# A change to a kernel

A Trainium2 kernel in Tile. Each change is traced through the code before it is run; then its result is given, and at the end why.

## The inputs

From the reference program:

~~~python
D_MODEL = 1024
BATCH = 1
SEQ = 1024
DEPTH = 2
CTX_LEN = 256
GRID_W = 64
HEAD_DIM = 64
N_HEADS = D_MODEL // HEAD_DIM
CONV_CH = D_MODEL // 2
FOURIER_CH = D_MODEL // 2
FOURIER_GROUP = 64
CONV_WIDTH = 3
WIN_ROWS = 8
WIN_COLS = 16
D_FF = 4 * D_MODEL
N_MOD = 6
EPS = 1e-6
kernel_name = "hybrid_conv_fourier_natten_dit_trunk"
_drawn_inputs = setup_inputs
def setup_inputs(seed: int = 0) -> dict:
    key = jax.random.key(seed)
    ks = jax.random.split(key, 20)
    n_even = (DEPTH + 1) // 2
    n_odd = DEPTH // 2
    f32 = jnp.float32
    def nrm(k, shape, s):
        return jax.random.normal(k, shape, f32) * s
    return {
        "x": nrm(ks[0], (BATCH, SEQ, D_MODEL), 1.0),
        "c": nrm(ks[1], (BATCH, D_MODEL), 1.0),
        "ctx": nrm(ks[2], (BATCH, CTX_LEN, D_MODEL), 1.0),
        "c_ctx": nrm(ks[3], (D_MODEL,), 1.0),
        "ada_w": nrm(ks[4], (DEPTH, D_MODEL, N_MOD * D_MODEL), 0.5 * D_MODEL ** -0.5),
        "ada_b": nrm(ks[5], (DEPTH, N_MOD * D_MODEL), 0.02),
        "norm_mix_g": 1.0 + nrm(ks[6], (DEPTH, D_MODEL), 0.02),
        "norm_mlp_g": 1.0 + nrm(ks[7], (DEPTH, D_MODEL), 0.02),
        "mlp_w1": nrm(ks[8], (DEPTH, D_MODEL, D_FF), D_MODEL ** -0.5),
        "mlp_w2": nrm(ks[9], (DEPTH, D_FF, D_MODEL), D_FF ** -0.5),
        "ab_w_in": nrm(ks[10], (n_even, D_MODEL, 3 * CONV_CH + FOURIER_CH), D_MODEL ** -0.5),
        "ab_conv_w": nrm(ks[11], (n_even, CONV_WIDTH, CONV_CH), CONV_WIDTH ** -0.5),
        "ab_w_out": nrm(ks[12], (n_even, CONV_CH + FOURIER_CH, D_MODEL), (CONV_CH + FOURIER_CH) ** -0.5),
        "na_w_qkv": nrm(ks[13], (n_odd, D_MODEL, 3 * N_HEADS * HEAD_DIM), D_MODEL ** -0.5),
        "na_q_g": 1.0 + nrm(ks[14], (n_odd, HEAD_DIM), 0.02),
        "na_k_g": 1.0 + nrm(ks[15], (n_odd, HEAD_DIM), 0.02),
        "na_rpb": nrm(ks[16], (n_odd, N_HEADS, 2 * WIN_ROWS - 1, 2 * WIN_COLS - 1), 0.1),
        "na_w_out": nrm(ks[17], (n_odd, N_HEADS * HEAD_DIM, D_MODEL), (N_HEADS * HEAD_DIM) ** -0.5),
    }
def setup_inputs(seed=0):
    import zlib
    import numpy as np
    out = dict(_drawn_inputs(seed))
    spreads = {}
    factors = {'ctx': 25.504,
     'norm_mix_g': 5.741,
     'norm_mlp_g': 36.92,
     'na_q_g': 200.0,
     'na_k_g': 200.0,
     'na_rpb': 200.0,
     'c_ctx': 8.0,
     'na_w_qkv': 8.0,
     'na_w_out': 8.0}
    for name, (base, spread) in spreads.items():
        noise = np.random.default_rng([zlib.crc32(name.encode()), seed]).standard_normal(out[name].shape)
        drawn = base * np.exp(spread * noise) if base else spread * noise
        out[name] = __import__('jax').numpy.asarray(drawn.astype(out[name].dtype))
    for name, factor in factors.items():
        out[name] = (out[name] * factor).astype(out[name].dtype)
    return out
~~~

## The kernel

This version passes the check below. Parts that the changes do not touch are left out, as marked.

~~~python
from contextlib import ExitStack
import concourse.bass as bass
import concourse.tile as tile
from concourse import mybir
from concourse.masks import make_identity
from concourse._compat import with_exitstack
F32 = mybir.dt.float32
F32R = mybir.dt.float32r
BF16 = mybir.dt.bfloat16
AF = mybir.ActivationFunctionType
ALU = mybir.AluOpType
AX = mybir.AxisListType
PSUM = bass.MemoryType.PSUM
DRAM = bass.MemoryType.DRAM
P = 128
D = 1024
DT = 8
NLAT = 1024
NCTX = 256
NTOK = NLAT + NCTX
EPS = 1e-6
CHUNKS = [(0, 512, 0), (512, 512, 0), (1024, 256, 1)]
BIG = -1.0e38
def rev(ap2d, hi, lo):
    if lo == 0:
        return ap2d[:, hi::-1]
    return ap2d[:, hi:lo - 1:-1]
@with_exitstack
def trunk(ctx: ExitStack, tc, x_t, cx_t, vecs, cc, ada, ada_t, w_in, w_out_2, w_out_4, mlp_w1, mlp_w2, w_qkv, na_w_out_2, na_w_out_4, bias_pad,
          dft_lat, dft_ctx, dft_ch, att_mask, out):
    nc = tc.nc
    PE, ACT, DVE, POOL, SP = nc.tensor, nc.scalar, nc.vector, nc.gpsimd, nc.sync
    pp = ctx.enter_context(tc.tile_pool(name="pp", bufs=1))
    wp = ctx.enter_context(tc.tile_pool(name="wp", bufs=4))
    psp = ctx.enter_context(tc.tile_pool(name="psp", bufs=8, space=PSUM))
    dr = ctx.enter_context(tc.tile_pool(name="dr", bufs=1, space=DRAM))
    def bank():
        return psp.tile([P, 512], F32, tag="ps", name="ps")
    waiting = []
    fillers = []
    def after(n, fn):
        waiting.append([n, fn])
    def tick(fill=0):
        for w in waiting:
            w[0] -= 1
        while waiting and min(w[0] for w in waiting) <= 0:
            k = min(range(len(waiting)), key=lambda a: waiting[a][0])
            waiting.pop(k)[1]()
        for _ in range(fill):
            if fillers:
                fillers.pop(0)()
    def flush():
        while waiting or fillers:
            tick(1)
    ident = pp.tile([P, P], F32, name="ident")
    make_identity(nc, ident)
    ones = pp.tile([P, P], F32, name="ones")
    POOL.memset(ones, 1.0)
    def transpose(dst, src, rows=P):
        PE.transpose(dst, src, ident[:rows, :rows])
    vec = pp.tile([P, 160], F32, name="vec")
    SP.dma_start(vec, vecs)
    def ada_bias(l):
        return vec[:, 48 * l:48 * l + 48]
    def gain(which, l):
        return vec[:, 96 + 16 * which + 8 * l:96 + 16 * which + 8 * l + 8]
    def conv_tap(w, j):
        return vec[:, 144 + 4 * w + j:144 + 4 * w + j + 1]
    mods = [pp.tile([P, 48, 2], F32, name=f"mods{l}") for l in range(2)]
    gtile = [[pp.tile([P, DT, 2], F32, name=f"g{l}{k}") for k in range(2)] for l in range(2)]
    ctx5 = ExitStack()
    bp = ctx5.enter_context(tc.tile_pool(name="bigp", bufs=1))
    x_all = [(pp if i < 2 else bp).tile([P, DT, w], F32, name=f"xT{i}") for i, (_, w, _) in enumerate(CHUNKS)]
    xT = [[x_all[i][:, d, :] for i in range(3)] for d in range(DT)]
    slot, ntmp = [NTOK], [4]
    def big(name, dt=F32R):
        return bp.tile([P, slot[0]], dt, tag="big", name=name, bufs=24)
    def tmp(dt=F32):
        return bp.tile([P, 512], dt, tag="tmp", name="tmp", bufs=ntmp[0])
    def keep():
        return bp.tile([P, 512], F32, tag="ny", name="ny", bufs=3)
    cond, th = tmp()[:, 0:16], tmp()[:, 0:16]
    ACT.activation(th, vec[:, 128:144], AF.Tanh, scale=0.5)
    DVE.scalar_tensor_tensor(out=cond, in0=th, scalar=1.0, in1=vec[:, 128:144], op0=ALU.add, op1=ALU.mult)
    ACT.activation(th[:, 0:1], ones[:, 0:1], AF.Abs_reciprocal_sqrt)
    condT = bp.tile([P, DT, 32], F32, tag="ny", name="condT", bufs=3)
    POOL.memset(condT, 0.0)
    for s in range(2):
        DVE.tensor_scalar(out=condT[:, :, s], in0=cond[:, 8 * s:8 * s + 8], scalar1=0.5, scalar2=None, op0=ALU.mult)
    cond_d = dr.tile([2, D], F32, name="cond_d")
    row, rth = tmp()[0:16, 0:P], tmp()[0:16, 0:P]
    SP.dma_start(row, cc)
    ACT.activation(rth, row, AF.Tanh, scale=0.5)
    DVE.scalar_tensor_tensor(out=rth, in0=rth, scalar=1.0, in1=row, op0=ALU.add, op1=ALU.mult)
    DVE.tensor_scalar(out=rth, in0=rth, scalar1=0.5, scalar2=None, op0=ALU.mult)
    SP.dma_start(cond_d.rearrange("s (k p) -> (s k) p", p=P), rth)
    qk_gain = pp.tile([P, 2], F32, name="qk_gain")
    DVE.tensor_scalar(out=qk_gain[:, 0:1], in0=vec[:, 156:157], scalar1=0.125, scalar2=None, op0=ALU.mult)
    DVE.tensor_copy(qk_gain[:, 1:2], vec[:, 157:158])
    ada_next, ada_raw = [], []
    def ada_issue():
        l, m, kq, dh = ada_next.pop(0)
        raw = wp.tile([P, D], F32, tag="wraw", name="raw", bufs=3)
        SP.dma_start(raw, ada_t[l, m, kq, dh])
        ada_raw.append((l, m, kq, dh, raw))
    def ada_half(m, hf):
        raws = []
        for q in range(4):
            raw = big("araw", F32)[:, 0:D]
            SP.dma_start(raw.rearrange("p (k n) -> p k n", k=2),
                         ada[m, 2 * q:2 * q + 2, :, 512 * hf:512 * hf + 512].rearrange("k p n -> p k n"))
            raws.append(raw)
        def products():
            pa = bank()
            for kt in range(DT):
                for j in range(4):
                    o = 512 * (kt % 2) + j * P
                    PE.matmul(pa[32 * j:32 * j + 32, 0:P], lhsT=condT[:, kt, :], rhs=raws[kt // 2][:, o:o + P],
                              start=(kt == 0), stop=(kt == DT - 1), skip_group_check=True)
            sb = tmp()
            ACT.copy(sb[:, 0:P], pa[:, 0:P])
            pt = bank()
            transpose(pt[:, 0:P], sb[:, 0:P])
            o = 8 * m + 4 * hf
            DVE.tensor_tensor(
                out=mods[0][:, o:o + 4, :], in0=pt[:, 0:P].rearrange("p (j s) -> p j s", s=32)[:, :, 0:2],
                in1=ada_bias(0)[:, o:o + 4].unsqueeze(2).broadcast_to([P, 4, 2]), op=ALU.add)
            if m == 1:
                make_gain(0, 0, 4 * hf, 4 * hf + 4)
        return products
    def make_gain(l, k, d0=0, d1=DT):
        DVE.scalar_tensor_tensor(
            out=gtile[l][k][:, d0:d1, :], in0=mods[l][:, 24 * k + 8 + d0:24 * k + 8 + d1, :], scalar=1.0,
            in1=gain(k, l)[:, d0:d1].unsqueeze(2).broadcast_to([P, d1 - d0, 2]), op0=ALU.add, op1=ALU.mult)
    cond_b = bp.tile([P, 2, 256], F32, name="cond_b")
    junk = bp.tile([P, 256], BF16, name="junk")
    parts = bp.tile([P, 4, DT, 2], F32, name="parts")
    in_cond = []
    def ada_cond(kq):
        if in_cond != [kq]:
            in_cond[:] = [kq]
            SP.dma_start(cond_b, cond_d[:, kq * 256:kq * 256 + 256].unsqueeze(0).broadcast_to([P, 2, 256]))
    def ada_step():
        l, m, kq, dh, raw = ada_raw.pop(0)
        for d in range(4):
            for s in range(2):
                DVE.tensor_tensor_reduce(out=junk, in0=raw[:, d * 256:d * 256 + 256], in1=cond_b[:, s, :], op0=ALU.mult,
                                         op1=ALU.add, scale=1.0, scalar=0.0, accum_out=parts[:, kq, 4 * dh + d, s:s + 1])
        if ada_raw:
            ada_cond(ada_raw[0][2])
        if (kq, dh) == ada_last(m):
            mm = mods[l][:, 8 * m:8 * m + 8, :]
            DVE.tensor_tensor(out=parts[:, 0:2], in0=parts[:, 0:2], in1=parts[:, 2:4], op=ALU.add)
            DVE.tensor_tensor(out=mm, in0=parts[:, 0], in1=parts[:, 1], op=ALU.add)
            DVE.tensor_tensor(out=mm, in0=mm, in1=ada_bias(l)[:, 8 * m:8 * m + 8].unsqueeze(2).broadcast_to([P, DT, 2]), op=ALU.add)
            if m % 3 == 1:
                make_gain(l, m // 3)
    def ada_order(m):
        return [(kq, dh) for kq in (range(4) if m % 2 == 0 else range(3, -1, -1)) for dh in range(2)]
    def ada_last(m):
        return ada_order(m)[-1]
    def ada_filler():
        if ada_raw:
            ada_step()
        if ada_next:
            ada_issue()
            if len(ada_raw) == 1:
                ada_cond(ada_raw[0][2])
    def split_act(dst_hi, dst_lo, src, lo_eng):
        ACT.copy(dst_hi, src)
        lo_eng.tensor_tensor(out=dst_lo, in0=src, in1=dst_hi.bitcast(F32), op=ALU.subtract)
    def pieces(src, n):
        raw = wp.tile([P, D], F32, tag="wraw", bufs=3, name="raw")
        SP.dma_start(raw[:, 0:512 * n], src)
        ws = []
        for i in range(n):
            w = wp.tile([P, 1024], F32R, tag="wsp", name="wsp")
            split_act(w[:, 0:512], w[:, 512:1024], raw[:, 512 * i:512 * i + 512], POOL)
            ws.append(w)
        return ws
    plan = []
    ready = []
    def plan_dense(w, ms):
        plan.append([(w[m], 2) for m in ms])
    def plan_partial(w):
        for m in range(w.shape[0]):
            plan.append([(w[m], 1)])
    def ahead(live):
        while plan and live + sum(len(u) for u in ready) + sum(n for _, n in plan[0]) <= 4:
            ready.append([w for a in plan.pop(0) for w in pieces(*a)])
    def take():
        if not ready:
            ready.append([w for a in plan.pop(0) for w in pieces(*a)])
        u = ready.pop(0)
        ahead(len(u))
        return u
    def mm3(ps, whi, wlo, ahi, alo, first, last):
        PE.matmul(ps, lhsT=whi, rhs=ahi, start=first, stop=False)
        PE.matmul(ps, lhsT=whi, rhs=alo, start=False, stop=False)
        PE.matmul(ps, lhsT=wlo, rhs=ahi, start=False, stop=last)
    def dense(pcs, ci, ahi, alo, ks=(0, DT), ps=None):
        off, w, _ = CHUNKS[ci]
        if ps is None:
            ps = bank()
        for kt in range(*ks):
            pc = pcs[kt // 4]
            q = kt % 4
            mm3(ps[:, :w], pc[:, q * P:q * P + P], pc[:, 512 + q * P:512 + q * P + P],
                ahi[kt][:, off:off + w], alo[kt][:, off:off + w], kt == 0, kt == DT - 1)
        return ps
    def residual(ps, dt, ci, l, k):
        s = CHUNKS[ci][2]
        DVE.scalar_tensor_tensor(out=xT[dt][ci], in0=ps, scalar=mods[l][:, 24 * k + 16 + dt, s:s + 1],
                                 in1=xT[dt][ci], op0=ALU.mult, op1=ALU.add)
    def partial_groups(ahi, alo, l, k, cis, kt, done=None, lag=0):
        nm = 512 // (kt * P)
# ... lines 217 to 219 left out
        def run(m, ci, lo_k, hi_k):
            off, w, _ = CHUNKS[ci]
            if m % nm == 0 and ("m", m // nm) not in state:
                state["m", m // nm] = take()[0]
            pc = state["m", m // nm]
            if (m, ci) not in state:
                state[m, ci] = bank()
            ps = state[m, ci]
            for q in range(lo_k, hi_k):
                o = q * n + (m % nm) * P
                mm3(ps[:, :w], pc[:, o:o + P], pc[:, 512 + o:512 + o + P],
                    ahi[q][:, off:off + w], alo[q][:, off:off + w], q == 0, q == kt - 1)
            if hi_k == kt:
                residual(ps[:, :w], m, ci, l, k)
                if done:
                    done(m, ci)
        order = [(m, ci) for m in range(DT) for ci in cis]
        for i, (m, ci) in enumerate(order):
            if i < lag:
                out_.append(lambda m=m, ci=ci: run(m, ci, 0, kt - 1))
# ... lines 240 to 245 left out
    def rsqrt_newton(v, y, t):
        ACT.activation(y, v, AF.Abs_reciprocal_sqrt)
        DVE.scalar_tensor_tensor(out=t, in0=y, scalar=-0.5, in1=y, op0=ALU.mult, op1=ALU.mult)
        DVE.tensor_tensor(out=t, in0=t, in1=v, op=ALU.mult)
        DVE.scalar_tensor_tensor(out=y, in0=t, scalar=1.5, in1=y, op0=ALU.add, op1=ALU.mult)
    class Norm:
        def __init__(self, l, k, hi, lo, room=None):
            self.l, self.k, self.hi, self.lo = l, k, hi, lo
            self.acc, self.y = {}, {}
            self.room = room or (lambda ci, which: keep())
        def square(self, dt, ci):
            w = CHUNKS[ci][1]
            if dt == 0:
                self.acc[ci] = self.room(ci, 0)
                ACT.activation(self.acc[ci][:, :w], xT[dt][ci], AF.Square)
                return
            sq = tmp()
            ACT.activation(sq[:, :w], xT[dt][ci], AF.Square)
            DVE.tensor_tensor(out=self.acc[ci][:, :w], in0=self.acc[ci][:, :w], in1=sq[:, :w], op=ALU.add)
        def stat(self, ci, ps=None):
            w = CHUNKS[ci][1]
            if ps is None:
                ps = bank()
                PE.matmul(ps[:, :w], lhsT=ones, rhs=self.acc[ci][:, :w], start=True, stop=True)
            v, y, t = tmp(), self.room(ci, 1), tmp()
            DVE.tensor_scalar(out=v[:, :w], in0=ps[:, :w], scalar1=1.0 / D, scalar2=EPS, op0=ALU.mult, op1=ALU.add)
            rsqrt_newton(v[:, :w], y[:, :w], t[:, :w])
            self.y[ci] = y
        def out(self, dt, ci):
            off, w, s = CHUNKS[ci]
            g = gtile[self.l][self.k][:, dt, s:s + 1]
            sh = mods[self.l][:, 24 * self.k + dt, s:s + 1]
            y = self.y[ci]
            a = tmp()
            hs = self.hi[dt][:, off:off + w]
            ls = self.lo[dt][:, off:off + w]
            if dt % 2 == 0:
                DVE.scalar_tensor_tensor(out=a[:, :w], in0=xT[dt][ci], scalar=g, in1=y[:, :w], op0=ALU.mult, op1=ALU.mult)
                ACT.activation(hs, a[:, :w], AF.Identity, bias=sh)
                DVE.scalar_tensor_tensor(out=ls, in0=a[:, :w], scalar=sh, in1=hs.bitcast(F32), op0=ALU.add, op1=ALU.subtract)
            else:
                POOL.tensor_tensor(out=a[:, :w], in0=xT[dt][ci], in1=y[:, :w], op=ALU.mult)
                ACT.activation(a[:, :w], a[:, :w], AF.Identity, bias=sh, scale=g)
                ACT.copy(hs, a[:, :w])
                DVE.tensor_tensor(out=ls, in0=a[:, :w], in1=hs.bitcast(F32), op=ALU.subtract)
        def all_out(self, ci):
            for dt in range(DT):
                self.out(dt, ci)
        def start(self, ci):
            self.stat(ci)
            self.all_out(ci)
    plan_dense(w_in, [0, 4])
    plan_dense(w_in, [8])
    for j in range(1, 4):
        for g in range(3):
            plan_dense(w_in, [4 * g + j])
        if j == 2:
            plan_partial(w_out_2[0])
    for t in range(4):
        plan_dense(w_in, [12 + t])
    plan_partial(w_out_2[1])
    plan_partial(w_out_4)
    plan_partial(w_out_4)
    def plan_mlp(l):
        for fc in range(8):
            if fc == 0:
                plan_dense(mlp_w1[l], [0, 1])
                plan_dense(mlp_w1[l], [2])
                plan_dense(mlp_w1[l], [3])
            else:
                for f in range(4):
                    plan_dense(mlp_w1[l], [4 * fc + f])
            plan_partial(mlp_w2[l, fc])
            if fc == 7:
                plan_partial(mlp_w2[l, fc])
    plan_mlp(0)
    def load_x(ci):
        off, w, s = CHUNKS[ci]
        src = (x_t[:, off:off + w] if s == 0 else cx_t).rearrange("(a p) t -> p a t", p=P)
        for q in range(0, DT, 4):
            SP.dma_start(x_all[ci][:, q:q + 4, :], src[:, q:q + 4, :])
    def sums(ci):
        off, w, _ = CHUNKS[ci]
        acc = sq0[:, off:off + w]
        for dt in range(DT):
            if dt == 0:
                ACT.activation(acc, xT[dt][ci], AF.Square)
                continue
            sq = big("sq", F32)[:, 0:w]
            ACT.activation(sq, xT[dt][ci], AF.Square)
            DVE.tensor_tensor(out=acc, in0=acc, in1=sq, op=ALU.add)
        ps = bank()
        PE.matmul(ps[:, :w], lhsT=ones, rhs=acc, start=True, stop=True)
        return ps
    h_hi = [big(f"hh{d}") for d in range(DT)]
    h_lo = [big(f"hl{d}") for d in range(DT)]
    sq0 = big("sq0", F32)
    y0 = big("y", F32)
    norm = Norm(0, 0, h_hi, h_lo, lambda ci, which: y0[:, CHUNKS[ci][0]:CHUNKS[ci][0] + CHUNKS[ci][1]])
    first = [ada_half(m, 0) for m in (1, 0)]
    for ci in range(2):
        load_x(ci)
    ahead(0)
    load_x(2)
    first[0]()
    first[1]()
    first += [ada_half(m, 1) for m in (1, 0)]
    ada_next.extend((0, m) + o for m in range(2, 6) for o in ada_order(m))
    fillers.extend([ada_filler] * 33)
    y_hi, y_lo = [], []
    axs = {}
    def evac_x(j, ci, ps):
        off, w, _ = CHUNKS[ci]
        if ci == 0:
            axs[j] = big("ax", F32)
        ACT.copy(axs[j][:, off:off + w], ps[:, :w])
    def evac_c(j, ci, ps):
        off, w, _ = CHUNKS[ci]
        ax = axs[j]
        DVE.tensor_tensor(out=ax[:, off:off + w], in0=ps[:, :w], in1=ax[:, off:off + w], op=ALU.mult)
    def conv(j):
        ax, cv = axs[j], big("cv", F32)
        for o, n in ((0, NLAT), (NLAT, NCTX)):
            POOL.tensor_scalar(out=cv[:, o:o + n], in0=ax[:, o:o + n], scalar1=conv_tap(1, j), scalar2=0.0, op0=ALU.mult, op1=ALU.add)
            DVE.scalar_tensor_tensor(out=cv[:, o + 1:o + n], in0=ax[:, o:o + n - 1], scalar=conv_tap(0, j),
                                     in1=cv[:, o + 1:o + n], op0=ALU.mult, op1=ALU.add)
            DVE.scalar_tensor_tensor(out=cv[:, o:o + n - 1], in0=ax[:, o + 1:o + n], scalar=conv_tap(2, j),
                                     in1=cv[:, o:o + n - 1], op0=ALU.mult, op1=ALU.add)
        return cv
    def evac_b(j, ci, ps, cv, yh, yl):
        off, w, _ = CHUNKS[ci]
        cs_ = cv[:, off:off + w]
        DVE.tensor_tensor(out=cs_, in0=ps[:, :w], in1=cs_, op=ALU.mult)
        split_act(yh[:, off:off + w], yl[:, off:off + w], cs_, POOL)
    for j in range(4):
        if j == 0:
            pcs = take()
            open_ = {}
            for hf in range(2):
                if hf:
                    first[2]()
                    first[3]()
                for ci in range(3):
                    if hf == 0:
                        norm.stat(ci, sums(ci))
                    for dt in range(4 * hf, 4 * hf + 4):
                        norm.out(dt, ci)
                    for g, ev in ((0, evac_x), (1, evac_c)):
                        ps = dense(pcs[2 * g:2 * g + 2], ci, h_hi, h_lo, (4 * hf, 4 * hf + 4), open_.get((ci, g)))
                        open_[ci, g] = ps
                        if hf:
                            ev(0, ci, ps)
        else:
            for ev in (evac_x, evac_c):
                pcs = take()
                for ci in range(3):
                    ps = dense(pcs, ci, h_hi, h_lo)
                    ev(j, ci, ps)
                    tick(ci < 2)
        pcs = take()
        cv = conv(j)
        yh, yl = big("yh"), big("yl")
        for ci in range(3):
            ps = dense(pcs, ci, h_hi, h_lo)
            evac_b(j, ci, ps, cv, yh, yl)
            tick(ci < 2)
        y_hi.append(yh)
        y_lo.append(yl)
        if j == 2:
            for g in partial_groups(y_hi[0:2], y_lo[0:2], 0, 0, (0, 1, 2), 2):
                g()
                tick()
    fT = []
    for t in range(4):
        pcs = take()
        f = big("fT", F32)
        for ci, (off, w, s) in enumerate(CHUNKS):
            ps = dense(pcs, ci, h_hi, h_lo)
            ACT.copy(f[:, off:off + w], ps[:, :w])
            tick(ci < 2)
        fT.append(f)
    flush()
    fc_ = keep()
    alt = fc_[:, 296:298]
    POOL.memset(alt[:, 0:1], 1.0 / 32)
    POOL.memset(alt[:, 1:2], -1.0 / 32)
    alt_c = fc_[:, 298:300]
    POOL.memset(alt_c[:, 0:1], 1.0 / 16)
    POOL.memset(alt_c[:, 1:2], -1.0 / 16)
    chm = fc_[:, 0:256]
    SP.dma_start(chm, dft_ch)
    ex = fc_[:, 256:272].rearrange("p (a b) -> p a b", b=4)
    pr2 = fc_[:, 272:280].rearrange("p (a b) -> p a b", b=2)
    fold, cs = [], []
    def fold_tile(t):
        f = fT[t]
        fo = big("fold", F32)
        for base, n, eo, oo in ((0, 1024, 0, 512), (1024, 256, 1024, 1152)):
            hn = n // 2
            fwd = f[:, base + 1:base + hn]
            bwd = rev(f, base + n - 1, base + hn + 1)
            DVE.tensor_tensor(out=fo[:, eo + 1:eo + hn], in0=fwd, in1=bwd, op=ALU.add)
            DVE.tensor_tensor(out=fo[:, oo + 1:oo + hn], in0=fwd, in1=bwd, op=ALU.subtract)
            ACT.copy(fo[:, eo:eo + 1], f[:, base:base + 1])
            POOL.memset(fo[:, oo:oo + 1], 0.0)
        DVE.tensor_reduce(out=pr2[:, t, :], in_=f[:, 0:1024].rearrange("p (n two) -> p two n", two=2), axis=AX.X, op=ALU.add)
        ACT.copy(ex[:, t, 0:1], f[:, 512:513])
        ACT.copy(ex[:, t, 2:3], f[:, 1152:1153])
        DVE.tensor_tensor(out=ex[:, t, 1:2], in0=pr2[:, t, 0:1], in1=pr2[:, t, 1:2], op=ALU.subtract)
        ACT.copy(ex[:, t, 3:4], f[:, 512:513])
        fold.append(fo)
    def tables(n):
        raw = wp.tile([P, D], F32, tag="wraw", bufs=3, name="raw")
        SP.dma_start(raw, dft_lat[n])
        for i in range(2):
            t = big("cs")
            split_act(t[:, 0:512], t[:, 512:1024], raw[:, 512 * i:512 * i + 512], POOL if i else DVE)
            cs.append(t)
    def table_ctx():
        raw = wp.tile([P, D], F32, tag="wraw", bufs=3, name="raw")
        SP.dma_start(raw[:, 0:512], dft_ctx)
        for i in range(2):
            split_act(cs[2 * i][:, 1024:1280], cs[2 * i + 1][:, 1024:1280], raw[:, 256 * i:256 * i + 256], DVE)
    groups = partial_groups(y_hi[2:4], y_lo[2:4], 0, 0, (0, 1, 2), 2)
    for i, g in enumerate(groups):
        g()
        if i % 3 == 0 and i < 12:
# ... lines 473 to 478 left out
    ps = bank()
    for t in range(4):
        PE.matmul(ps[:, 4 * t:4 * t + 4], lhsT=chm[:, 0:P], rhs=ex[:, t, :], start=True, stop=True, skip_group_check=True)
    ACT.copy(gx.rearrange("p a b -> p (a b)"), ps[:, 0:16])
    g_t = [[big("gc") for _ in range(4)], [big("gs") for _ in range(4)]]
    for n in (4, 0, 1, 2, 3):
        for part in range(2):
            ps = bank()
            base = (512 * part + n * P) if n < 4 else (1024 + 128 * part)
            for t in range(4):
                PE.matmul(ps[:, t * P:(t + 1) * P], lhsT=fold[t][:, base:base + P], rhs=chm[:, part * P:part * P + P],
                          start=True, stop=True, skip_group_check=True)
            if n < 4:
                g = g_t[part][n]
                ACT.copy(g[:, 0:512], ps)
                DVE.tensor_tensor(out=g[:, 512:1024], in0=ps, in1=g[:, 0:512].bitcast(F32), op=ALU.subtract)
            else:
                for half in range(2):
                    hi = g_t[part][half][:, 1024:1280]
                    lo = g_t[part][2 + half][:, 1024:1280]
                    src = ps[:, half * 256:half * 256 + 256]
                    ACT.copy(hi, src)
                    DVE.tensor_tensor(out=lo, in0=src, in1=hi.bitcast(F32), op=ALU.subtract)
    f_hi, f_lo = [], []
    for mt in range(4):
        fy = [tmp() for _ in range(3)]
        psc = bank()
        for part in range(2):
            o = 1024 + (mt % 2) * P
            mm3(psc[:, 0:256], g_t[part][mt // 2][:, o:o + P], g_t[part][2 + mt // 2][:, o:o + P],
                cs[2 * part][:, 1024:1280], cs[2 * part + 1][:, 1024:1280], part == 0, part == 1)
        pab = []
        for part in range(2):
            ps = bank()
            for n in range(4):
                g = g_t[part][n]
                cc = cs[4 * part + n]
                mm3(ps, g[:, mt * P:mt * P + P], g[:, 512 + mt * P:512 + mt * P + P],
                    cc[:, 0:512], cc[:, 512:1024], n == 0, n == 3)
# ... lines 518 to 520 left out
        DVE.scalar_tensor_tensor(out=two(fy[2][:, 0:256]), in0=alt_c.unsqueeze(1).broadcast_to([P, 128, 2]), scalar=gx[:, mt, 2:3],
                                 in1=two(psc[:, 0:256]), op0=ALU.mult, op1=ALU.add)
        DVE.scalar_tensor_tensor(out=two(a), in0=alt.unsqueeze(1).broadcast_to([P, 256, 2]), scalar=gx[:, mt, 0:1],
                                 in1=two(pab[0]), op0=ALU.mult, op1=ALU.add)
        DVE.tensor_tensor(out=fy[0], in0=a, in1=pab[1], op=ALU.subtract)
        DVE.tensor_tensor(out=rev(fy[1], 511, 1), in0=a[:, 1:512], in1=pab[1][:, 1:512], op=ALU.add)
        ACT.mul(fy[1][:, 0:1], gx[:, mt, 1:2], 1.0 / 32)
        fh, fl = big("fh"), big("fl")
        for ci, (off, w, _) in enumerate(CHUNKS):
            split_act(fh[:, off:off + w], fl[:, off:off + w], fy[ci][:, :w], DVE if ci == 1 else POOL)
        f_hi.append(fh)
        f_lo.append(fl)
    m_hi = [big(f"mh{d}") for d in range(DT)]
    m_lo = [big(f"ml{d}") for d in range(DT)]
    norm = Norm(0, 1, m_hi, m_lo)
    def close_stream(ga, gb, first, norm, wait=0):
        for g in ga:
            g()
        todo = []
        for ci in first:
            todo.append(lambda ci=ci: norm.stat(ci))
            todo.extend(lambda ci=ci, dt=dt: norm.out(dt, ci) for dt in range(DT))
        per = -(-len(todo) // max(1, len(gb) - 1 - wait))
        for i, g in enumerate(gb):
            g()
            if i >= wait:
# ... lines 547 to 549 left out
        for t in todo:
            t()
    close_stream(partial_groups(f_hi, f_lo, 0, 0, (0, 2), 4, done=norm.square, lag=3),
                 partial_groups(f_hi, f_lo, 0, 0, (1,), 4, done=norm.square), (0, 2), norm)
    def mlp(l, norm, cis, late, fill, end):
        hh, hl = norm.hi, norm.lo
        nf = 8
        def up(pcs, ci, uh, ul, between=None):
            off, w, _ = CHUNKS[ci]
            ps = dense(pcs, ci, hh, hl)
            if between:
                between()
            r, q = tmp(), tmp()
            ACT.activation(r[:, :w], ps[:, :w], AF.Relu)
            hs = uh[:, off:off + w]
            ACT.activation(hs, r[:, :w], AF.Square)
            POOL.tensor_tensor(out=q[:, :w], in0=r[:, :w], in1=r[:, :w], op=ALU.mult)
            DVE.tensor_tensor(out=ul[:, off:off + w], in0=q[:, :w], in1=hs.bitcast(F32), op=ALU.subtract)
        order = [ci for ci in cis if ci != late] + [late]
        for fc in range(nf):
            uh = [big("uh") for _ in range(4)]
            ul = [big("ul") for _ in range(4)]
            f = 0
            if fc == 0:
                pcs = take()
                for n, ci in enumerate(order):
                    for i in range(2):
                        w = pcs[2 * i:2 * i + 2]
                        if (n, i) == (0, 1 - l):
                            up(w, ci, uh[i], ul[i], lambda: norm.stat(late))
                            norm.all_out(late)
                        else:
                            up(w, ci, uh[i], ul[i])
                f = 2
            while f < 4:
                pcs = take()
                for ci in order:
                    up(pcs, ci, uh[f], ul[f])
                    tick(fill and ci < 2)
                f += 1
# ... lines 590 to 599 left out
    def end0(uh, ul):
        a_hi.extend(big(f"ah{d}") for d in range(DT))
        a_lo.extend(big(f"al{d}") for d in range(DT))
        close_stream(partial_groups(uh, ul, 0, 1, (0, 2), 4, done=norm1.square),
                     partial_groups(uh, ul, 0, 1, (1,), 4, done=norm1.square), (0,), norm1, wait=0)
    ada_next.extend((1, m) + o for m in range(6) for o in ada_order(m))
    fillers.extend([ada_filler] * 49)
    mlp(0, norm, (0, 2, 1), 1, 1, end0)
    q_d = dr.tile([8, 2, P, NLAT], F32R, name="q_d")
    k_d = dr.tile([8, 2, P, NTOK], F32R, name="k_d")
    v_d = dr.tile([NTOK, D], F32, name="v_d")
    def load_qkv(u, kind, kts):
        ws = []
        for kt in kts:
            if kt % 2 == 0:
                raw2 = wp.tile([P, D], F32, tag="wraw", bufs=3, name="raw")
                SP.dma_start(raw2.rearrange("p (a b) -> p a b", a=2), w_qkv[kind, u, kt:kt + 2].rearrange("a p n -> p a n"))
            raw = raw2[:, 512 * (kt % 2):512 * (kt % 2) + 512]
            wt = wp.tile([P, 1024], F32R, tag="wsp", name="wsp") if kt < 4 else big("wq")
            split_act(wt[:, 0:512], wt[:, 512:1024], raw, POOL if kt % 2 else DVE)
            ws.append(wt)
        return ws
    def raw_tile(n, dt=F32):
        return wp.tile([P, D], dt, tag="wraw", bufs=3, name="raw")[:, 0:n]
    def load_bias(tb, h):
        base = bias_pad[h:h + 1, 0:1]
        SP.dma_start(tb.rearrange("p a b -> p (a b)"), bass.AP(tensor=base.tensor, offset=base.offset, ap=[[31, 16], [1, 8], [1, 16 * 31]]))
    def bias(bm, tb, mask, o):
        n, b0 = {0: (3, 0), 384: (2, 8), 640: (2, 0)}[o]
        sl = slice(o, o + n * P)
        four = lambda v: v[:, sl].rearrange("p (c a w) -> p c a w", a=16, w=8)
        POOL.tensor_tensor(out=four(bm), in0=tb[:, :, b0:b0 + 8 * n].rearrange("p a (c w) -> p c a w", w=8),
                           in1=four(mask), op=ALU.add)
    def query_blocks(qs, qn_):
        ACT.copy(qs.rearrange("p (c i j) -> p i c j", c=8, i=16)[:, ::-1, :, ::-1],
                 qn_.rearrange("p (i c j) -> p i c j", i=16, c=8))
    def first_head():
        qn_, bm, tb = raw_tile(NLAT), raw_tile(896), raw_tile(16 * 31).rearrange("p (a b) -> p a b", b=31)
        SP.dma_start(qn_, q_d[0, :, 0:64, :].bitcast(F32))
        SP.dma_start(bm, att_mask)
        load_bias(tb, 0)
        for o in (384, 0, 640):
            bias(bm, tb, bm, o)
        qs = raw_tile(NLAT, F32R)
        query_blocks(qs, qn_)
        return qs, bm
    outs = lambda ci, d0, d1: [lambda d=d: norm1.out(d, ci) for d in range(d0, d1)]
    later = {0: [lambda: norm1.stat(2)], 1: outs(2, 0, 4) + [lambda: norm1.stat(1)], 2: outs(2, 4, 8), 3: outs(1, 0, 3), 4: outs(1, 3, 6), 5: outs(1, 6, 8)}
    units = [(u, kind) for u in range(2) for kind in (1, 0, 2)]
    ws = load_qkv(*units[0], range(8))
    for n, (u, kind) in enumerate(units):
        tiles = [0, 1, 2, 3] + ([] if kind == 0 else [8, 9]) + [4, 5, 6, 7]
        nxt = []
        for i, tt in enumerate(tiles):
            ps = bank()
            for kt in range(DT):
                ah = a_hi[kt][:, tt * P:(tt + 1) * P]
                al = a_lo[kt][:, tt * P:(tt + 1) * P]
                wh, wl = ws[kt][:, 0:512], ws[kt][:, 512:1024]
                PE.matmul(ps, lhsT=ah, rhs=wh, start=(kt == 0), stop=False)
                PE.matmul(ps, lhsT=ah, rhs=wl, start=False, stop=False)
                PE.matmul(ps, lhsT=al, rhs=wh, start=False, stop=(kt == DT - 1))
            if n == 0:
                for f in later.get(i, ()):
                    f()
            tick()
            if n + 1 == len(units) and i == 0:
                head0 = first_head()
            if n + 1 == len(units) and i == 3:
                ACT.activation(bp.tile([P, 24], F32, tag="sm", name="sm", bufs=2)[:, 0:1], ones[:, 0:1], AF.Exp)
            if n + 1 < len(units):
                if i == len(tiles) - 4:
                    nxt = load_qkv(*units[n + 1], range(4, 8))
                if i == len(tiles) - 1:
                    nxt = load_qkv(*units[n + 1], range(0, 4)) + nxt
            if kind == 2:
                vt = tmp()
                ACT.copy(vt, ps)
                (ACT if n + 1 == len(units) else SP).dma_start(v_d[tt * P:(tt + 1) * P, u * 512:u * 512 + 512], vt)
                continue
            sq = tmp()
            ACT.activation(sq, ps, AF.Square)
            sm = bp.tile([P, 24], F32, tag="sm", name="sm", bufs=2)
            ss, yy, ee = sm[:, 0:8], sm[:, 8:16], sm[:, 16:24]
            DVE.tensor_reduce(out=ss, in_=sq.rearrange("p (h d) -> p h d", d=64), axis=AX.X, op=ALU.add)
            DVE.tensor_scalar(out=ss, in0=ss, scalar1=1.0 / 64, scalar2=EPS, op0=ALU.mult, op1=ALU.add)
            rsqrt_newton(ss, yy, ee)
            qn = keep()
            DVE.tensor_tensor(out=qn.rearrange("p (h d) -> p h d", d=64), in0=ps.rearrange("p (h d) -> p h d", d=64),
                              in1=yy.unsqueeze(2).broadcast_to([P, 8, 64]), op=ALU.mult)
            def turn(qn=qn, kind=kind, u=u, tt=tt):
                pt = bank()
                for q in range(4):
                    transpose(pt[:, q * P:(q + 1) * P], qn[:, q * P:(q + 1) * P])
                th_, tl_ = tmp(F32R), tmp(F32R)
                gg = qk_gain[:, kind:kind + 1]
                ACT.activation(th_, pt, AF.Identity, scale=gg)
                DVE.scalar_tensor_tensor(out=tl_, in0=pt, scalar=gg, in1=th_.bitcast(F32), op0=ALU.mult, op1=ALU.subtract)
                dst = q_d if kind == 0 else k_d
                for hl, src in enumerate((th_, tl_)):
                    SP.dma_start(dst[u * 4:u * 4 + 4, hl, :, tt * P:(tt + 1) * P].rearrange("a p t -> p a t").bitcast(F32),
                                 src.rearrange("p (a t) -> p a t", a=4).bitcast(F32))
# ... lines 702 to 710 left out
    op_ = ctx.enter_context(tc.tile_pool(name="op", bufs=4, reuse_waits="tile"))
    ap = ctx7.enter_context(tc.tile_pool(name="atp", bufs=2, reuse_waits="tile"))
    maskt = ap.tile([P, 896], F32, name="maskt", bufs=1)
    def load_v(pr):
        vt = ap.tile([P, 10, P], F32, tag="vt", name="vt")
        win = v_d[0:NLAT, pr * P:(pr + 1) * P].rearrange("(r c w) d -> c r w d", c=8, w=8)
        for c in range(8):
            SP.dma_start(vt[:, c, :], win[c])
        SP.dma_start(vt[:, 8:10, :], v_d[NLAT:NTOK, pr * P:(pr + 1) * P].rearrange("(a p) d -> p a d", p=P))
        return vt
    def load_keys(h):
        pr, e = divmod(h, 2)
        kht = ap.tile([P, NTOK], F32R, tag="kh", name="kh", bufs=2)
        klt = ap.tile([P, NTOK], F32R, tag="kl", name="kl", bufs=2)
        for n, kk in enumerate((kht, klt)):
            SP.dma_start(kk.bitcast(F32), k_d[pr, n:n + 1, e * 64:e * 64 + 64, :].broadcast_to([2, 64, NTOK]).bitcast(F32))
        return kht, klt
    def load_tb(h):
        tb = ap.tile([P, 16, 31], F32, tag="tb", name="tb", bufs=2)
        load_bias(tb, h)
        return tb
    def load_head(h, tb=None):
        pr, e = divmod(h, 2)
        if tb is None:
            tb = load_tb(h)
        qn_ = raw_tile(NLAT)
        SP.dma_start(qn_, q_d[pr, :, e * 64:e * 64 + 64, :].bitcast(F32))
        return qn_, tb, load_keys(h)
    def queries(ld):
        qn_, tb, keys = ld
        qs = ap.tile([P, NLAT], F32R, tag="qs", name="qs", bufs=2)
        bm = ap.tile([P, 896], F32, tag="bm", name="bm", bufs=2)
        query_blocks(qs, qn_)
        return qs, *keys, bm
    def window(t):
        if t == 0:
            return 0, 2, 384
        if t == 7:
            return 6, 2, 640
        return t - 1, 3, 0
    o_hi, o_lo = [], []
    cur = {}
    def scores(h, k):
# ... lines 754 to 756 left out
        for e in range(2):
# ... lines 758 to 760 left out
            sl = bank()
            for n, kk in enumerate((kh, kl)):
                kw = kk[:, 0:NLAT].rearrange("p (r c w) -> p c r w", c=8, w=8)[:, c0:c0 + nb]
                PE.matmul(sl[:, 0:nb * P], lhsT=lq, rhs=kw, start=(n == 0), stop=(n == 1))
            for n, kk in enumerate((kh, kl)):
                PE.matmul(sc[:, e * 256:e * 256 + 256], lhsT=lq, rhs=kk[:, NLAT:NTOK], start=(n == 0), stop=(n == 1), skip_group_check=True)
            sls.append(sl)
        mx = ap.tile([P, 8], F32, tag="mx", name="mx", bufs=4)
        ps_ = []
        sbs = []
        for e in range(2):
            _, nb, bo = window(2 * k + e)
            n = nb * P
            sb = ap.tile([P, 384], F32, tag="sb", name="sb", bufs=3)
            DVE.tensor_tensor_reduce(out=sb[:, 0:n], in0=sls[e][:, 0:n], in1=bm[:, bo:bo + n], op0=ALU.add, op1=ALU.max,
                                     scale=1.0, scalar=-3.0e38, accum_out=mx[:, e:e + 1])
            sbs.append(sb)
        DVE.tensor_reduce(out=mx[:, 2:4], in_=sc.rearrange("p (a b) -> p a b", a=2), axis=AX.X, op=ALU.max)
        DVE.scalar_tensor_tensor(out=mx[:, 4:6], in0=mx[:, 0:2], scalar=0.0, in1=mx[:, 2:4], op0=ALU.add, op1=ALU.max)
        DVE.tensor_scalar(out=mx[:, 6:8], in0=mx[:, 4:6], scalar1=-1.0, scalar2=None, op0=ALU.mult)
        sums = ap.tile([P, 6], F32, tag="sums", name="sums", bufs=3)
        for e in range(2):
            n = window(2 * k + e)[1] * P
            p = ap.tile([P, 640], F32, tag="p", name="p", bufs=6)
            ACT.activation(p[:, 0:n], sbs[e][:, 0:n], AF.Exp, bias=mx[:, 6 + e:7 + e], accum_out=sums[:, e:e + 1])
            ACT.activation(p[:, n:n + 256], sc[:, e * 256:e * 256 + 256], AF.Exp, bias=mx[:, 6 + e:7 + e], accum_out=sums[:, 2 + e:3 + e])
            ps_.append(p)
        cur["p", h, k] = ps_, sums
    def scale_p(h, k):
        ps_, sums = cur["p", h, k]
        DVE.tensor_tensor(out=sums[:, 4:6], in0=sums[:, 0:2], in1=sums[:, 2:4], op=ALU.add)
        DVE.reciprocal(sums[:, 4:6], sums[:, 4:6])
        for e, eng in ((0, DVE), (1, POOL)):
            n = window(2 * k + e)[1] * P + 256
            eng.tensor_scalar(out=ps_[e][:, 0:n], in0=ps_[e][:, 0:n], scalar1=sums[:, 4 + e:5 + e], scalar2=0.0, op0=ALU.mult, op1=ALU.add)
    def turn_p(h, k):
        pts, _ = cur.pop(("p", h, k))
        pT = [ap.tile([P, 640], F32, tag="pT", name="pT", bufs=4) for _ in range(2)]
# ... lines 799 to 810 left out
    def values(h, k):
# ... lines 812 to 827 left out
        if e == 0:
            cur["o"] = [op_.tile([P, NLAT], F32R, tag=t, name=t) for t in ("oh", "ol")]
        oh, ol = cur["o"]
        rows = slice(64 * e, 64 * e + 64)
        ou = ap.tile([P, NLAT], F32, tag="ou", name="ou", bufs=2)
# ... lines 833 to 878 left out
    bp = ctx6.enter_context(tc.tile_pool(name="bigp2", bufs=1, reuse_waits="tile"))
# ... lines 880 to 882 left out
    norm = Norm(1, 1, m_hi, m_lo)
    close_stream(partial_groups(o_hi[6:], o_lo[6:], 1, 0, (0,), 2, done=norm.square, lag=3),
                 partial_groups(o_hi[4:], o_lo[4:], 1, 0, (1,), 4, done=norm.square), (0,), norm, wait=2)
    def end1(uh, ul):
        def store(m, ci):
            off, w, _ = CHUNKS[ci]
            SP.dma_start(out[m * P:(m + 1) * P, off:off + w], xT[m][ci])
        for ci in range(2):
            for g in partial_groups(uh, ul, 1, 1, (ci,), 4, done=store):
                g()
    mlp(1, norm, (0, 1), 1, 0, end1)
    ctx6.close()
_INS = ["x", "c", "ctx", "c_ctx", "ada_w", "ada_b", "norm_mix_g", "norm_mlp_g", "mlp_w1", "mlp_w2",
# ... lines 896 to 922 left out
def laid_out(inp):
# ... lines 924 to 927 left out
    parts = [cols(inp["ada_b"]), cols(inp["norm_mix_g"]), cols(inp["norm_mlp_g"]), cols(inp["c"]), cols(inp["c_ctx"]),
             cols(inp["ab_conv_w"]), np.tile(inp["na_q_g"].reshape(-1, 1), (2, 1)), np.tile(inp["na_k_g"].reshape(-1, 1), (2, 1))]
    parts = np.concatenate(parts, 1)
    vecs[:, :parts.shape[1]] = parts
    def tall(w):
        return c(w.reshape(8, P, -1, P).transpose(2, 1, 0, 3).reshape(-1, P, 8 * P))
    def flat(w, kt):
        n = 512 // kt
        return c(w.reshape(kt, P, D // n, n).transpose(2, 1, 0, 3).reshape(-1, P, 512))
# ... lines 937 to 958 left out
def kernel(**inputs):
# ... lines 960 to 966 left out
    for name, a in laid_out({n: _np.asarray(inputs[n]) for n in _INS}).items():
        arrays[f"in_{name}_dram"] = a
        args.append(nc.dram_tensor(f"in_{name}_dram", a.shape, _mybir.dt.from_np(a.dtype), kind="ExternalInput").ap())
    out = nc.dram_tensor("out_0_dram", (D, NLAT), _mybir.dt.float32, kind="ExternalOutput").ap()
# ... lines 971 to 975 left out
~~~

## The check

Each version is built for the chip and then run in the instruction-level simulator with its race detector on. The run must end, and the outputs must be finite and agree with the reference within bounds. A version can fail by a data race, a semaphore race, a deadlock, NaN or inf, wrong values, a read of memory that it has not written, or a refusal by the build. The simulator fills memory that was never written with NaN and refuses most reads of bytes that still belong to an earlier tile. Tile gives a tile its slot at its first write; tiles of one tag take their slots in the order in which the code first writes them, while other ready work may be reordered; a deadlock over slots is found when the kernel is built.

## Change 1, to the kernel above

~~~diff
--- before.py
+++ after.py
@@ -82,7 +82,6 @@
     cond, th = tmp()[:, 0:16], tmp()[:, 0:16]
     ACT.activation(th, vec[:, 128:144], AF.Tanh, scale=0.5)
     DVE.scalar_tensor_tensor(out=cond, in0=th, scalar=1.0, in1=vec[:, 128:144], op0=ALU.add, op1=ALU.mult)
-    ACT.activation(th[:, 0:1], ones[:, 0:1], AF.Abs_reciprocal_sqrt)
     condT = bp.tile([P, DT, 32], F32, tag="ny", name="condT", bufs=3)
     POOL.memset(condT, 0.0)
     for s in range(2):
@@ -91,6 +90,7 @@
     row, rth = tmp()[0:16, 0:P], tmp()[0:16, 0:P]
     SP.dma_start(row, cc)
     ACT.activation(rth, row, AF.Tanh, scale=0.5)
+    ACT.activation(th[:, 0:1], ones[:, 0:1], AF.Abs_reciprocal_sqrt)
     DVE.scalar_tensor_tensor(out=rth, in0=rth, scalar=1.0, in1=row, op0=ALU.add, op1=ALU.mult)
     DVE.tensor_scalar(out=rth, in0=rth, scalar1=0.5, scalar2=None, op0=ALU.mult)
     SP.dma_start(cond_d.rearrange("s (k p) -> (s k) p", p=P), rth)
@@ -294,7 +294,6 @@
         def start(self, ci):
             self.stat(ci)
             self.all_out(ci)
-    plan_dense(w_in, [0, 4])
     plan_dense(w_in, [8])
     for j in range(1, 4):
         for g in range(3):
@@ -324,29 +323,33 @@
         src = (x_t[:, off:off + w] if s == 0 else cx_t).rearrange("(a p) t -> p a t", p=P)
         for q in range(0, DT, 4):
             SP.dma_start(x_all[ci][:, q:q + 4, :], src[:, q:q + 4, :])
-    def sums(ci):
+    def squares(ci, d0, d1, acc, eng):
         off, w, _ = CHUNKS[ci]
-        acc = sq0[:, off:off + w]
-        for dt in range(DT):
-            if dt == 0:
+        acc = acc[:, off:off + w]
+        for dt in range(d0, d1):
+            if dt == d0:
                 ACT.activation(acc, xT[dt][ci], AF.Square)
                 continue
             sq = big("sq", F32)[:, 0:w]
             ACT.activation(sq, xT[dt][ci], AF.Square)
-            DVE.tensor_tensor(out=acc, in0=acc, in1=sq, op=ALU.add)
+            eng.tensor_tensor(out=acc, in0=acc, in1=sq, op=ALU.add)
+    def sums(ci, accs):
+        off, w, _ = CHUNKS[ci]
         ps = bank()
-        PE.matmul(ps[:, :w], lhsT=ones, rhs=acc, start=True, stop=True)
+        for i, acc in enumerate(accs):
+            PE.matmul(ps[:, :w], lhsT=ones, rhs=acc[:, off:off + w], start=(i == 0), stop=(i == len(accs) - 1))
         return ps
     h_hi = [big(f"hh{d}") for d in range(DT)]
     h_lo = [big(f"hl{d}") for d in range(DT)]
-    sq0 = big("sq0", F32)
+    sq0, sq1 = big("sq0", F32), big("sq1", F32)
     y0 = big("y", F32)
     norm = Norm(0, 0, h_hi, h_lo, lambda ci, which: y0[:, CHUNKS[ci][0]:CHUNKS[ci][0] + CHUNKS[ci][1]])
     first = [ada_half(m, 0) for m in (1, 0)]
-    for ci in range(2):
-        load_x(ci)
-    ahead(0)
+    load_x(0)
+    w0 = [pieces(w_in[4 * g][:, 0:512], 1)[0] for g in range(2)]
+    load_x(1)
     load_x(2)
+    w0 += [pieces(w_in[4 * g][:, 512:1024], 1)[0] for g in range(2)]
     first[0]()
     first[1]()
     first += [ada_half(m, 1) for m in (1, 0)]
@@ -379,22 +382,41 @@
         split_act(yh[:, off:off + w], yl[:, off:off + w], cs_, POOL)
     for j in range(4):
         if j == 0:
-            pcs = take()
             open_ = {}
-            for hf in range(2):
+            def part(ci, hf, g):
+                open_[ci, g] = dense(w0[g::2], ci, h_hi, h_lo, (4 * hf, 4 * hf + 4), open_.get((ci, g)))
                 if hf:
-                    first[2]()
-                    first[3]()
-                for ci in range(3):
-                    if hf == 0:
-                        norm.stat(ci, sums(ci))
-                    for dt in range(4 * hf, 4 * hf + 4):
-                        norm.out(dt, ci)
-                    for g, ev in ((0, evac_x), (1, evac_c)):
-                        ps = dense(pcs[2 * g:2 * g + 2], ci, h_hi, h_lo, (4 * hf, 4 * hf + 4), open_.get((ci, g)))
-                        open_[ci, g] = ps
-                        if hf:
-                            ev(0, ci, ps)
+                    (evac_x, evac_c)[g](0, ci, open_[ci, g])
+            def outs(ci, hf):
+                for dt in range(4 * hf, 4 * hf + 4):
+                    norm.out(dt, ci)
+            squares(0, 0, 8, sq0, DVE)
+            squares(1, 0, 4, sq0, DVE)
+            norm.stat(0, sums(0, [sq0]))
+            squares(1, 4, 8, sq1, POOL)
+            outs(0, 0)
+            part(0, 0, 0)
+            norm.stat(1, sums(1, [sq0, sq1]))
+            squares(2, 0, 4, sq0, POOL)
+            outs(1, 0)
+            part(0, 0, 1)
+            squares(2, 4, 8, sq1, DVE)
+            part(1, 0, 0)
+            norm.stat(2, sums(2, [sq0, sq1]))
+            outs(2, 0)
+            part(1, 0, 1)
+            part(2, 0, 0)
+            part(2, 0, 1)
+            first[2]()
+            first[3]()
+            outs(0, 1)
+            part(0, 1, 0)
+            outs(1, 1)
+            part(0, 1, 1)
+            outs(2, 1)
+            for ci in (1, 2):
+                for g in range(2):
+                    part(ci, 1, g)
         else:
             for ev in (evac_x, evac_c):
                 pcs = take()
~~~

### Trace

1. Hunks, in order.
 - Prologue: the `Abs_reciprocal_sqrt` into `th[:, 0:1]` moves after the `Tanh` into `rth` (tag "tmp").
 - Plan: `plan_dense(w_in, [0, 4])` goes.
 - `sums` splits into `squares(ci, d0, d1, acc, eng)` and `sums(ci, accs)`; a new tile `sq1` (tag "big").
 - Loading: `ahead(0)` becomes four one-piece loads into `w0` (tags "wraw", "wsp"), placed around the x loads.
 - The j == 0 block becomes a straight list of `squares`, `norm.stat`, `outs`, `part`; tags "big", "tmp", "ps".

2. Moved activation. First writes of tag "tmp" (4 slots) are `th`, `cond`, `row`, `rth`: one slot each, all fresh. The moved line writes `th[:, 0:1]` after DVE read `th` for `cond`, a write after a read which Tile tracks. Does the longer life of `th` close a ring? Its release waits for the moved activation, which may run after the `rth` tanh; that tanh waits for `SP.dma_start(row, cc)`, and that DMA needs no slot anybody holds. The next "tmp" tile is `sb` in `products`, later. No later line reads the value of `th`. No ring.

3. Piece contents. `tall` gives `w_in[m]` as 128 x 1024 with k-tile q at columns 128q. `pieces(w_in[4 * g][:, 0:512], 1)` loads `raw[:, 0:512]` and splits it to hi in 0:512 and lo in 512:1024, so it carries k-tiles 0 to 3; the other call carries 4 to 7. The list is [g0 first, g1 first, g0 second, g1 second]. `w0[g::2]` for g = 0 gives entries 0 and 2, for g = 1 entries 1 and 3. In `dense`, `pc = pcs[kt // 4]` takes entry 0 for kt 0 to 3 and entry 1 for 4 to 7. The slices match the old `pcs[2 * g:2 * g + 2]`.

4. Plan order. With the [0, 4] unit gone and `ahead(0)` gone, `ready` is empty. The first `take()` now runs after the j == 0 block, pops [8], which is what the following `evac_b` needs, and `ahead(2)` adds [1]: 2 + 0 + 2 <= 4. The sequence matches the loop from there.

5. Tag "wsp", 4 slots: `w0` fills all four. The tiles of [8] are first written after the last `part` in the code; their writers wait for `w0` readers, which depend on nothing from [8]. Tag "wraw", 3 slots: the fourth raw DMA waits for the first raw's `ACT.copy` and POOL subtract. Those need the raw DMA and a fresh "wsp" slot, both earlier. SP stalls at most until they end; the second-half `araw` DMAs behind it are not needed by them.

6. Tag "big", 24 slots. The first four `araw` of each of two halves take 8, the second pair 8: 16 in use. `sq0` and seven temporaries from `squares(0, 0, 8, sq0, DVE)` make 24 even if the first eight `araw` are still held. The next temporary waits for a DVE add or for `first[0]()`/`first[1]()`, neither of which needs a "big" slot. Then `y0`, `sq1`, and `hh0..3`, `hl0..3`: held at once are 8 `araw` + `sq0`, `sq1`, `y0` + 8 = 19, so five rotate for `sq`. Before `hh4` is first written, `first[2]()` and `first[3]()` end the eight `araw`, and `sums(2, ...)` ends `sq0` and `sq1`. That leaves 9 + 8 = 17, then `axs[0]`. Enough at every point.

7. Is every column of `sq0` and `sq1` written before its read? ci 0: `sq0[:, 0:512]` from dt 0 to 7, read alone by `sums(0, [sq0])`. ci 1: `sq0[:, 512:1024]` starts at dt 0 with dt 1 to 3 added; `sq1[:, 512:1024]` starts at dt == d0 == 4 with 5 to 7 added; both calls precede `sums(1, [sq0, sq1])`. ci 2: columns 1024:1280, `sq0` on POOL, `sq1` on DVE, both before `norm.stat(2, ...)`. The never-written `sq1[:, 0:512]` has no reader. Each dt is counted once.

8. POOL operands. `eng.tensor_tensor` on POOL has `acc` and `sq` in SBUF, fp32, and its output in SBUF. The Trainium skill's PSUM page bars GpSimd from PSUM only; none is touched. ACT writes `acc` and `sq`, POOL reads them: cross-engine edges that Tile generates. Successive POOL adds on one `acc` use the same partitions throughout, so the warning of the skill's GPSIMD page on a different core's partitions is not met.

9. The statistics sum. For `accs` of length 2 the flags are start True/stop False, then False/True in one bank, one closed group; for length 1 both True. By the skill's PSUM page the first clears the bank's bits and the second adds. The bank is new and no other group shares it.

10. "ps" banks, 8. Open groups reach (0,0), (0,1), (1,0), (1,1), (2,0), (2,1) = 6. `sums` banks end when the DVE `tensor_scalar` in `stat` has read them. At `first[2]()`, `pa` and `pt` make exactly 8; `pt` waits only for `ACT.copy` out of `pa`. `first[3]()` takes the banks those release, through `sb` and the DVE write to `mods`. Could an earlier point exceed this? `sums(2)` comes with three groups open: 4. No ring.

11. Who feeds `out`? `outs(ci, 0)` reads gains and shifts for dt 0 to 3, written by `first[0]` (m = 1) and `first[1]` (m = 0). `outs(ci, 1)` reads dt 4 to 7, written by `first[2]`, `first[3]`, called just before. `self.y[ci]` is set by `stat(ci, ...)` before each `outs(ci, 0)`. `part(ci, 0, g)` always follows `outs(ci, 0)`, and `part(ci, 1, g)` follows `outs(ci, 1)`: for ci 0 the order is outs, g0, (outs 1), g1; for 1 and 2 after `outs(2, 1)`.

12. Group continuation. The second half passes `open_.get((ci, g))`, the bank from the first half, with kt 4 to 7, start False, stop at 7. `evac_x(0, 0)` creates `axs[0]` in `part(0, 1, 0)`; `evac_c(0, 0)` follows; for ci 1 and 2 g runs 0 then 1, so `ax` is filled before being multiplied.

13. Names. `part` is later a loop variable and `outs` is rebound to a lambda; no earlier closure is called after that. `sums` in `scores` is local. The block had no `tick`, so filler counts are unchanged. Elided bodies are unaltered by the diff.

14. Forecast: every place closes. The riskiest new access is the split accumulation in `sq1` on POOL, reusing "big" slots beside eight live `araw`; it is closed by the `dt == d0` write and by the 19-slot count. A pass is expected, with the small remainder on slot scheduling.

Verdict before the run: it passes the check (chance of passing: 90 in 100).

### Result

The version passed the check.

## Why change 1 passed

A near version read memory that it had not written, or went out of bounds:

~~~text
RuntimeError: Attempt to read data for sbuf tensor g00_77 (id: 11) accessed memory that's uninitialized
~~~

From that version to this one:

~~~diff
--- before.py
+++ after.py
@@ -406,9 +406,9 @@
             outs(2, 0)
             part(1, 0, 1)
-            outs(0, 1)
             part(2, 0, 0)
             part(2, 0, 1)
             first[2]()
             first[3]()
+            outs(0, 1)
             part(0, 1, 0)
             outs(1, 1)
~~~

The place that could most easily have broken is the second half of the normalised rows. `outs(0, 1)` calls `norm.out` for dt 4 to 7, which reads `gtile[0][0][:, dt, s:s + 1]` and the shift `mods[0][:, dt, s:s + 1]`. Columns 4 to 7 of that gain tile, named `g00`, have one writer: `make_gain(0, 0, 4 * hf, 4 * hf + 4)` with `hf` 1, run inside `first[2]()` (m = 1). The matching shifts come from `first[3]()` (m = 0). In the passing version both calls stand just before `outs(0, 1)`, and `outs(1, 1)` and `outs(2, 1)` follow.

The near version called `outs(0, 1)` after `part(1, 0, 1)`, ahead of `first[2]()`. Tile makes a read wait only for writes the code has already issued, so nothing held the read back. The message names tensor `g00_77` as uninitialized, which fits the gain read; the message does not print the instruction, so the exact reader is likely the `g` operand of the dt 4 activity. The rule, from the message and the code, for a DVE operand such as `g`: its bytes must be written earlier in program order than the read. The earlier `outs(ci, 0)` calls need only columns 0 to 3, filled by `first[0]()` and `first[1]()`.

On a chip. No chip run of this version is shown, and a pass in the simulator leaves that open.

The trace in hindsight. The forecast was right. Step 11 decided it: it states that `outs(ci, 1)` reads dt 4 to 7 "written by `first[2]`, `first[3]`, called just before", which is exactly the order the near version lacked. Recounted against the code: 8 + 3 + 8 = 19 "big" slots with five to rotate, 17 before `axs[0]`, six open groups plus `pa` and `pt` for 8 banks, and 2 + 0 + 2 <= 4 in `ahead`. Step 14 named `sq1` as the riskiest access, while the near run broke on the gain tile. The pass settles the slot and bank doubts of steps 5, 6 and 10 for the build. Step 13 remarks that the diff leaves the left-out lines unaltered.

To carry over. When a block of calls is unrolled and reordered around deferred closures, list for each consumer the exact columns it reads and find the closure call that writes them earlier in the code, because a tile already partly written hides the missing half.
